# A change to a kernel

A Trainium2 kernel in Tile. Each change is traced through the code before it is run; then its result is given, and at the end why.

## The inputs

From the reference program:

~~~python
D_MODEL = 1024
BATCH = 1
SEQ = 1024
DEPTH = 1
DEC_BATCH = 1
DEC_SEQ = 1024
PAST_LEN = 128
N_MEM = 256
DA_HEADS = 4
DA_DH = D_MODEL // 16
DA_DV = 2 * DA_DH
DA_W = DA_HEADS * DA_DV
CV_W = D_MODEL // 4
CONV_K = 3
MX_HEADS = 4
MX_DH = D_MODEL // 16
MX_W = MX_HEADS * MX_DH
MIX_W = DA_W + CV_W + MX_W
QK_W = 2 * DA_HEADS * DA_DH
SPLITS = (QK_W, QK_W, DA_W, DA_W, CV_W, CV_W, CV_W, CV_W, MX_W, MX_W)
IN_W = sum(SPLITS)
ROPE_THETA = 500000.0
ROT_DIM = DA_DH // 4
Q_BLOCK = 128
ALPHA = (2 * DEPTH) ** 0.25
BETA = (8 * DEPTH) ** -0.25
LN_EPS = 1e-5
kernel_name = "hybrid_diffattn_shortconv_memxattn_encoder"
_first_inputs = setup_inputs
_narrow_inputs = setup_inputs
~~~

The reference program's inputs, by name, type and shape:

~~~text
x_prompt: float32 [1, 1024, 1024]
x_sample: float32 [1, 1024, 1024]
mem_prompt: float32 [1, 256, 1024]
mem_sample: float32 [1, 256, 1024]
in_ln_g: float32 [1024]
in_ln_b: float32 [1024]
w_in: float32 [1, 1024, 3584]
w_mem_kv: float32 [1, 1024, 512]
lam_q1: float32 [1, 64]
lam_k1: float32 [1, 64]
lam_q2: float32 [1, 64]
lam_k2: float32 [1, 64]
subln_g: float32 [1, 128]
conv_w: float32 [1, 3, 256]
w_o: float32 [1, 1024, 1024]
ln_g: float32 [1, 1024]
ln_b: float32 [1, 1024]
~~~

## The kernel

This version passes the check below.

~~~python
import heapq
import math
from contextlib import ExitStack
import numpy as np
import concourse.bass as bass
import concourse.tile as tile
from concourse import mybir
from concourse.masks import make_identity
from concourse._compat import with_exitstack
F32 = mybir.dt.float32
F32R = mybir.dt.float32r
AF = mybir.ActivationFunctionType
ALU = mybir.AluOpType
AX = mybir.AxisListType
PSUM = bass.MemoryType.PSUM
DRAM = bass.MemoryType.DRAM
P = 128
D = 1024
S = 1024
HS = 512
KB = D // P
H = 4
DH = 64
NMEM = 256
ROT = 16
THETA = 500000.0
ALPHA = 2.0 ** 0.25
EPS = 1e-5
LAM_INIT = 0.8 - 0.6 * math.exp(0.0)
QSCALE = DH ** -0.5
Q0, K0, V0, G0 = 0, 512, 1024, 1536
CB, CC, CH, CG = 2048, 2304, 2560, 2816
QM, GM = 3072, 3328
MKV = 3584
LAG = 2200
SETS = (("A", 1), ("B", 1), ("N", 6), ("V", 4), ("G", 4), ("CB", 2), ("CC", 2), ("CH", 2), ("CG", 2),
        ("QM", 2), ("GM", 2), ("MK", 2), ("MV", 2))
TILE = {}
for _n, _c in SETS:
    for _j in range(_c):
        TILE[_n, _j] = len(TILE)
NT = len(TILE)
def column_order():
    hc = np.arange(8)[:, None] * DH
    tiles = []
    for off in (0, ROT // 2):
        x = (hc + off + np.arange(ROT // 2)[None, :]).reshape(-1)
        tiles.append(np.concatenate([Q0 + x, K0 + x]))
    rest = (hc + ROT + np.arange(DH - ROT)[None, :]).reshape(-1)
    tiles.extend(np.concatenate([Q0 + rest, K0 + rest]).reshape(6, P))
    for base, n in ((V0, 4), (G0, 4), (CB, 2), (CC, 2), (CH, 2), (CG, 2), (QM, 2), (GM, 2), (MKV, 4)):
        for j in range(n):
            tiles.append(base + j * P + np.arange(P))
    return np.concatenate(tiles)
def rope_tables():
    inv = (np.float32(THETA) ** (-np.arange(0, ROT, 2, dtype=np.float32) / np.float32(ROT))).astype(np.float32)
    ang = np.arange(S, dtype=np.float32)[:, None] * inv[None, :]
    out = np.zeros((2, P, 2, HS), np.float32)
    for i, f in enumerate((np.cos, np.sin)):
        t = f(ang).astype(np.float32).T
        full = np.tile(t, (16, 1))
        full[:64] *= np.float32(QSCALE)
        out[0, :, i] = full[:, :HS]
        out[1, :, i] = full[:, HS:]
    return out
class Flow:
    def __init__(self):
        self.t, self.n, self.due = 0.0, 0, []
    def pe(self, ns):
        self.t += ns
        while self.due and self.due[0][0] <= self.t:
            heapq.heappop(self.due)[2]()
    def after(self, ns, fn):
        done = []
        def once():
            if not done:
                done.append(True)
                fn()
        self.n += 1
        heapq.heappush(self.due, (self.t + ns, self.n, once))
        return once
    def flush(self):
        while self.due:
            self.t = max(self.t, self.due[0][0])
            heapq.heappop(self.due)[2]()
@with_exitstack
def encoder(ctx, tc, x0, x1, xt1, memt, wt, wo, cols, lam4, rope, ln_rows, y0, y1):
    nc = tc.nc
    X, Y = (x0, x1), (y0, y1)
    fl = Flow()
    after = fl.after
    ctx.enter_context(tc.manual_schedule())
    pool = ctx.enter_context(tc.tile_pool(name="sb", bufs=1))
    dram = ctx.enter_context(tc.tile_pool(name="dr", bufs=1, space=DRAM))
    psS = ctx.enter_context(tc.tile_pool(name="psS", bufs=2, space=PSUM))
    psF = ctx.enter_context(tc.tile_pool(name="psF", bufs=1, space=PSUM))
    psT = ctx.enter_context(tc.tile_pool(name="psT", bufs=1, space=PSUM))
    psO = ctx.enter_context(tc.tile_pool(name="psO", bufs=1, space=PSUM))
    BUFS = dict(wraw=2, wh=2, wl=2, raw=2, kst=3, qraw=2, qd=3, vh=2, vl=2, e0=8, e1=1, tr=2, th=2, tl=2,
                ev=4, gt=2, og=2, sq=1, rb=1, xt=2, r0=4, cu=1, cy=1, small=16)
    def sb(shape, dt, tag, name):
        return pool.tile(shape, dt, tag=tag, name=name, bufs=BUFS.get(tag, 1))
    dma = nc.sync.dma_start
    V, G, A, T = nc.vector, nc.gpsimd, nc.scalar, nc.tensor
    def hi_of(out, x, scale=1.0):
        G.tensor_scalar(out, x, scale, 1.0, op0=ALU.mult, op1=ALU.mult)
    def lo_of(out, x, hi, eng=None):
        (eng or V).tensor_tensor(out, x, hi.bitcast(F32), op=ALU.subtract)
    def flat(t, offset, ap):
        return bass.AP(tensor=t.tensor, offset=t.offset + offset, ap=ap)
    const = {}
    def constants():
        ident = const["ident"] = pool.tile([P, P], F32, name="ident")
        make_identity(nc, ident)
        ones = const["ones"] = pool.tile([P, 1], F32, name="ones")
        G.memset(ones, 1.0)
        mhalf = const["mhalf"] = pool.tile([P, 8], F32, name="mhalf")
        G.memset(mhalf, -0.5)
        ccol = const["ccol"] = pool.tile([P, 32], F32, name="ccol")
        dma(ccol, cols)
        lamt = const["lamt"] = sb([P, 4, DH], F32, "rb", "lamt")
        dma(lamt, flat(lam4, 0, [[0, P], [DH, 4], [1, DH]]))
    def small_constants():
        ccol, lamt = const["ccol"], const["lamt"]
        gain = const["gain"] = pool.tile([P, 1], F32, name="gain")
        V.tensor_scalar(gain, ccol[:, 22:23], 0.5 * (1.0 - LAM_INIT), None, op0=ALU.mult)
        cwh = const["cwh"] = pool.tile([P, 2, 3], F32, name="cwh")
        V.tensor_scalar(cwh, ccol[:, 16:22].rearrange("p (j k) -> p j k", j=2), 0.5, None, op0=ALU.mult)
        lpr = sb([P, 2, DH], F32, "sq", "lpr")
        V.tensor_tensor(lpr[:, 0], lamt[:, 0], lamt[:, 1], op=ALU.mult)
        V.tensor_tensor(lpr[:, 1], lamt[:, 2], lamt[:, 3], op=ALU.mult)
        ls = pool.tile([P, 2], F32, name="ls")
        V.reduce_sum(ls, lpr, axis=AX.X)
        le = pool.tile([P, 2], F32, name="le")
        A.activation(le, ls, AF.Exp)
        lam = pool.tile([P, 1], F32, name="lam")
        V.tensor_scalar(lam, le[:, 0:1], le[:, 1:2], LAM_INIT, op0=ALU.subtract, op1=ALU.add)
        lamneg = const["lamneg"] = pool.tile([P, 1], F32, name="lamneg")
        V.tensor_scalar(lamneg, lam, -1.0, None, op0=ALU.mult)
    def dt_(shape, name):
        return dram.tile(shape, F32, name=name)
    qk_d = [dt_([16, DH, S], f"qk{g}") for g in range(2)]
    g_d = [dt_([H, P, S], f"gate{g}") for g in range(2)]
    qm_d = [dt_([2, P, S], f"qm{g}") for g in range(2)]
    gm_d = [dt_([2, P, S], f"gm{g}") for g in range(2)]
    km_d = dt_([2, P, 2 * NMEM], "km")
    vm_d = dt_([4, P, NMEM], "vm")
    mix_d = [[dt_([KB, P, HS], f"mix{g}_{i}") for i in range(2)] for g in range(2)]
    st_d = dt_([2, S], "st")
    stats = [pool.tile([P, 8, 2], F32, name=f"st{g}") for g in range(2)]
    hT = {}
    def new_hT(half):
        for k in range(KB):
            for n in "hl":
                hT[n, k, half] = sb([P, HS], F32R, f"{n}{k}_{half}", f"hT{n}{k}_{half}")
    def row_stats(g, t, xt):
        st = stats[g]
        bs = sb([P, 2, 6], F32, "small", "bs")
        for j in range(2):
            V.bn_stats(bs[:, j, :], xt[:, j * HS:(j + 1) * HS])
        mv = sb([P, 2], F32, "small", "mv")
        V.bn_aggr(mv, bs)
        ve = sb([P, 1], F32, "small", "ve")
        V.tensor_scalar(ve, mv[:, 1:2], EPS, None, op0=ALU.add)
        V.tensor_scalar(st[:, t, 0:1], mv[:, 0:1], -1.0, None, op0=ALU.mult)
        G.tensor_tensor(st[:, t, 1:2], ve, const["mhalf"][:, 0:1], op=ALU.pow)
    xs = []
    def load_x(t):
        xs.append(sb([P, D], F32, ("kst", "kst", "kst", "qd", "qd", "qd", "cu", "cy")[t], "x"))
        dma(xs[t], X[0][t * P:(t + 1) * P, :])
    def norm_tile(t):
        st = stats[0]
        V.tensor_scalar(xs[t], xs[t], st[:, t, 0:1], st[:, t, 1:2], op0=ALU.add, op1=ALU.mult)
    def norm_transpose(half, kb):
        gcol, bcol = const["ccol"][:, 0:8], const["ccol"][:, 8:16]
        pt = psS.tile([P, S], F32, tag="s", name="pt")[:, 0:HS]
        for i in range(4):
            T.transpose(pt[:, i * P:(i + 1) * P], xs[4 * half + i][:, kb * P:(kb + 1) * P], const["ident"])
        hf = sb([P, HS], F32, "xt", "hf")
        A.activation(hf, pt, AF.Identity, bias=bcol[:, kb:kb + 1], scale=gcol[:, kb:kb + 1])
        hi_of(hT["h", kb, half], hf)
        lo_of(hT["l", kb, half], hf, hT["h", kb, half])
        fl.pe(440)
    def stats_step(t):
        x = sb([P, D], F32, "cu" if t % 2 else "cy", "xs")
        dma(x, X[1][t * P:(t + 1) * P, :])
        def run():
            row_stats(1, t, x)
            if t == 7:
                for i in range(2):
                    after(2000, lambda i=i: dma(flat(st_d, i * S, [[1, P], [P, 8]]), stats[1][:, :, i]))
        after(5000, run)
    def second_norm(half, gap):
        gcol, bcol = const["ccol"][:, 0:8], const["ccol"][:, 8:16]
        rows = sb([P, 2, HS], F32, "cu" if half else "cy", "strow")
        dma(rows, flat(st_d, half * HS, [[0, P], [S, 2], [1, HS]]))
        new_hT(half)
        c = slice(half * HS, half * HS + HS)
        def step(kb):
            x = sb([P, HS], F32, "xt", "xt")
            dma(x, xt1[kb * P:(kb + 1) * P, c])
            hi, lo = hT["h", kb, half], hT["l", kb, half]
            after(2300, lambda: V.tensor_tensor(x, x, rows[:, 0], op=ALU.add))
            after(3000, lambda: V.tensor_tensor(x, x, rows[:, 1], op=ALU.mult))
            after(4100, lambda: A.activation(x, x, AF.Identity, bias=bcol[:, kb:kb + 1], scale=gcol[:, kb:kb + 1]))
            after(4800, lambda: hi_of(hi, x))
            after(5400, lambda: lo_of(lo, x, hi))
        for kb in range(KB):
            after(kb * gap, lambda kb=kb: step(kb))
    raws, split = {}, {}
    def weights_load(key):
        if key not in raws:
            raw = sb([P, D], F32, "wraw", "wraw")
            dma(raw, wt[TILE[key]])
            raws[key] = raw
    def weights_split(key, eng=None):
        if key not in split:
            weights_load(key)
            raw = raws.pop(key)
            wh = sb([P, D], F32R, "wh", "wh")
            wl = sb([P, D], F32R, "wl", "wl")
            hi_of(wh, raw)
            if eng is V:
                after(1500, lambda: lo_of(wl, raw, wh, V))
            else:
                lo_of(wl, raw, wh, G)
            split[key] = wh, wl
    class Fillers:
        def __init__(self, items):
            self.items = items
            self.i = self.k = self.bank = 0
            self.tiles = [(it[0], it[1]) if it[0] not in ("do", "out") else None for it in items]
        def done(self):
            return self.i >= len(self.items)
        def ahead(self, i):
            out = []
            for key in self.tiles[i:]:
                if key is not None and (not out or out[-1] != key):
                    out.append(key)
                if len(out) == 3:
                    break
            return out
        def step(self):
            while not self.done() and self.items[self.i][0] == "do":
                self.items[self.i][1]()
                self.i += 1
            if self.done():
                return False
            name, j, g, half = self.items[self.i]
            if name == "out":
                outs[8 * g + j].passes(half, self.k)
                self.k += 1
                if self.k == KB:
                    self.i += 1
                    self.k = 0
                return True
            key = (name, j)
            if self.k == 0:
                keys = self.ahead(self.i)
                for old in [o for o in split if o not in keys[:2]]:
                    del split[old]
                weights_split(key)
                self.keys = keys
                self.ps = self.next_bank(f"p{name}")
            wh, wl = split[key]
            kb, ps = self.k, self.ps
            k = slice(kb * P, (kb + 1) * P)
            if name in ("MK", "MV"):
                hh, hl = memh[kb][:, 0], memh[kb][:, 1]
            else:
                hh, hl = hT["h", kb, half], hT["l", kb, half]
            T.matmul(ps, wh[:, k], hh, start=kb == 0, stop=False)
            T.matmul(ps, wh[:, k], hl, start=False, stop=False)
            T.matmul(ps, wl[:, k], hh, start=False, stop=kb == KB - 1)
            self.k += 1
            if self.k == 1:
                if len(self.keys) > 1:
                    weights_split(self.keys[1], None if self.tiles[self.i] == self.tiles[self.i - 1] or self.i < n_first else V)
                if len(self.keys) > 2:
                    weights_load(self.keys[2])
            if self.k == KB:
                self.i += 1
                self.k = 0
                EVAC[name](ps, j, g, half)
            fl.pe(650)
            return True
        def next_bank(self, name):
            self.bank ^= 1
            return psF.tile([P, HS], F32, tag=f"f{self.bank}", name=name)
        def side_bank(self, shape, name):
            return psF.tile(shape, F32, tag=f"f{self.bank ^ 1}", name=name)
        def left(self):
            return sum(KB for it in self.items[self.i:] if it[0] != "do") - self.k
    def store(dst, src, ns=1500):
        after(ns, lambda: dma(dst, src))
    rot = {}
    def evac_a(ps, j, g, half):
        cs = sb([P, 2, HS], F32, "raw", "cs")
        dma(cs, rope[half])
        t = [sb([P, HS], F32, "ev", f"rt{i}") for i in range(2)]
        V.tensor_tensor(t[0], ps, cs[:, 0], op=ALU.mult)
        V.tensor_tensor(t[1], ps, cs[:, 1], op=ALU.mult)
        rot["a"] = cs, t
    def evac_b(ps, j, g, half):
        cs, t = rot["a"]
        u = [sb([P, HS], F32, "ev", f"ru{i}") for i in range(2)]
        V.tensor_tensor(u[0], ps, cs[:, 1], op=ALU.mult)
        V.tensor_tensor(u[1], ps, cs[:, 0], op=ALU.mult)
        def join():
            G.tensor_tensor(t[0], t[0], u[0], op=ALU.subtract)
            G.tensor_tensor(t[1], u[1], t[1], op=ALU.add)
            for i in range(2):
                store(qk_d[g][:, 48 + 8 * i:56 + 8 * i, half * HS:half * HS + HS], t[i], 2500)
        after(1500, join)
    def evac_n(ps, j, g, half):
        s = sb([P, HS], F32, "ev", "qks")
        A.activation(s, ps, AF.Copy, scale=QSCALE if j < 3 else 1.0)
        r, i = 0, j // 3
        while r < P:
            n, o = divmod((j % 3) * P + r, 48)
            cnt = min(48 - o, P - r)
            store(qk_d[g][8 * i + n, o:o + cnt, half * HS:half * HS + HS], s[r:r + cnt, :])
            r += cnt
    vhl = {}
    def evac_v(ps, j, g, half):
        s = sb([P, HS], F32, "ev", "vs")
        A.activation(s, ps, AF.Copy)
        if half == 0:
            vhl[g, j] = (sb([P, 8, P], F32R, "vh", "vh"), sb([P, 8, P], F32R, "vl", "vl"))
        vh, vl = (t[:, 4 * half:4 * half + 4, :] for t in vhl[g, j])
        def turn():
            pt = fillers.side_bank([P, 4, P], "pvt")
            for i in range(4):
                T.transpose(pt[:, i, :], s[:, i * P:(i + 1) * P], const["ident"])
            A.activation(vh, pt, AF.Copy)
            lo_of(vl, pt, vh)
            fl.pe(440)
        extra.append((fl.t + 3000, turn))
    def silu2(out, ps):
        th = sb([P, HS], F32, "ev", "tanh")
        A.activation(th, ps, AF.Tanh, scale=0.5)
        V.scalar_tensor_tensor(out, th, 1.0, ps, op0=ALU.add, op1=ALU.mult)
    def evac_gate(dst):
        def go(ps, j, g, half):
            s = sb([P, HS], F32, "ev", "gs")
            silu2(s, ps)
            store(dst[g][j, :, half * HS:half * HS + HS], s, 2500)
        return go
    def evac_qm(ps, j, g, half):
        s = sb([P, HS], F32, "ev", "qms")
        A.activation(s, ps, AF.Copy, scale=QSCALE)
        store(qm_d[g][j, :, half * HS:half * HS + HS], s)
    cv = {}
    def evac_cc(ps, j, g, half):
        s = sb([P, HS], F32, "ev", "ccs")
        A.activation(s, ps, AF.Copy)
        cv["c", half] = s
    def evac_ch(ps, j, g, half):
        if half == 0:
            cv["u"] = sb([P, S + 2], F32, "cu", "u")
            G.memset(cv["u"][:, 0:1], 0.0)
            G.memset(cv["u"][:, S + 1:S + 2], 0.0)
        u = cv["u"]
        V.tensor_tensor(u[:, 1 + half * HS:1 + half * HS + HS], ps, cv["c", half], op=ALU.mult)
        if half == 1:
            y = cv["y"] = sb([P, S], F32, "cy", "yc")
            cwh = const["cwh"]
            G.tensor_scalar(y, u[:, 0:S], cwh[:, j, 0:1], 1.0, op0=ALU.mult, op1=ALU.mult)
            for k in (1, 2):
                for i in range(2):
                    c = slice(i * HS, i * HS + HS)
                    after(1500 * (2 * k + i), lambda c=c, k=k: V.scalar_tensor_tensor(
                        y[:, c], u[:, k + c.start:k + c.stop], cwh[:, j, k:k + 1], y[:, c], op0=ALU.mult, op1=ALU.add))
    def evac_cb(ps, j, g, half):
        y = cv["y"][:, half * HS:half * HS + HS]
        V.tensor_tensor(y, ps, y, op=ALU.mult)
    def evac_cg(ps, j, g, half):
        s2 = sb([P, HS], F32, "ev", "s2")
        silu2(s2, ps)
        y = cv["y"]
        def join():
            G.tensor_tensor(s2, s2, y[:, half * HS:half * HS + HS], op=ALU.mult)
            store(mix_d[g][half][4 + j], s2, 2000)
        after(2000, join)
    memh = []
    def load_mem(kb):
        raw = sb([P, HS], F32, ("th", "tl", "og", "gt")[kb % 4], "mraw")
        dma(raw, memt[kb])
        memh.append([sb([P, 2, HS], F32R, "e0", "memh"), raw])
    def split_mem(kb):
        t, raw = memh[kb]
        A.activation(t[:, 0], raw, AF.Copy)
        lo_of(t[:, 1], raw, t[:, 0])
        memh[kb] = t
    def evac_mk(ps, j, g, half):
        s = sb([P, HS], F32, "ev", "mks")
        A.activation(s, ps, AF.Copy)
        store(km_d[j], s)
    def evac_mv(ps, j, g, half):
        s = sb([P, HS], F32, "ev", "mvs")
        A.activation(s, ps, AF.Copy)
        def turn():
            pt = fillers.side_bank([P, 4, P], "pmt")
            for i in range(4):
                T.transpose(pt[:, i, :], s[:, i * P:(i + 1) * P], const["ident"])
            o = sb([P, 4, P], F32, "ev", "mvo")
            A.activation(o, pt, AF.Copy)
            fl.pe(440)
            store(vm_d.rearrange("t p c -> p t c")[:, :, j * P:(j + 1) * P], o)
        extra.append((fl.t + 2000, turn))
    EVAC = dict(A=evac_a, B=evac_b, N=evac_n, V=evac_v, G=evac_gate(g_d), CB=evac_cb, CC=evac_cc, CH=evac_ch,
                CG=evac_cg, QM=evac_qm, GM=evac_gate(gm_d), MK=evac_mk, MV=evac_mv)
    extra = []
    def run_extra(force=False):
        while extra and (force or 4 <= fillers.k):
            due = min(extra, key=lambda x: x[0])
            if not force and due[0] > fl.t:
                return
            extra.remove(due)
            due[1]()
    class Job:
        def __init__(self, g, h, half):
            self.g, self.h, self.half = g, h, half
            self.mem = h is None
            self.t = {}
            self.tiles, self.qd, self.k, self.late, self.fresh = [], {}, None, [], []
        def load_keys(self):
            g, h = self.g, self.h
            if self.mem:
                self.kraw = sb([P, 4, NMEM], F32, "raw", "kmraw")
                for i in range(2):
                    dma(self.kraw[i * DH:(i + 1) * DH],
                        flat(km_d, g * NMEM, [[2 * NMEM, DH], [DH * 2 * NMEM, 4], [1, NMEM]]))
                self.vraw = sb([P, 2, NMEM], F32, "raw", "vmraw")
                dma(self.vraw, vm_d[2 * g:2 * g + 2].rearrange("t p c -> p t c"))
            else:
                self.kraw = []
                for c in range(2):
                    raw = sb([P, S], F32, "raw", "kraw")
                    dma(raw, flat(qk_d[g], (8 + 2 * h + c) * DH * S, [[0, 2], [S, DH], [1, S]]))
                    self.kraw.append(raw)
        def split_keys(self, c):
            if self.mem:
                if c == 0:
                    ks = sb([P, 4, NMEM], F32R, "kst", "kmst")
                    hi_of(ks, self.kraw)
                    raw = self.kraw
                    self.fresh.append(after(LAG, lambda: lo_of(ks[64:128], raw[64:128], ks[64:128], G)))
                    self.k = [ks]
                else:
                    v = sb([P, 8, 2, DH], F32R, "kst", "vmst")
                    raw = self.vraw.rearrange("p t (h d) -> p (t h) d", d=DH)
                    hi_of(v[:, :, 0, :], raw)
                    self.late.append(after(LAG, lambda: lo_of(v[:, :, 1, :], raw, v[:, :, 0, :])))
                    self.k.append(v)
            else:
                if c == 0:
                    self.k = []
                ks = sb([P, S], F32R, "kst", "kst")
                raw = self.kraw[c]
                hi_of(ks, raw)
                self.fresh.append(after(LAG, lambda: lo_of(ks[64:128, :], raw[64:128, :], ks[64:128, :], G)))
                self.k.append(ks)
        def load_q(self, i):
            if self.mem:
                raw = sb([P, 4, P], F32, "qraw", "qmraw")
                for r in range(2):
                    dma(raw[r * DH:(r + 1) * DH],
                        flat(qm_d[self.g], self.half * HS + i * P, [[S, DH], [DH * S, 4], [1, P]]))
            else:
                raw = sb([P, HS], F32, "qraw", "qraw")
                dma(raw, flat(qk_d[self.g], (2 * self.h + i) * DH * S + self.half * HS, [[0, 2], [S, DH], [1, HS]]))
            self.qd[i] = raw
        def split_q(self, i):
            raw = self.qd[i]
            qd = sb([P, 2] + list(raw.shape[1:]), F32R, "qd", "qd")
            hi_of(qd[:, 0], raw)
            self.fresh.append(after(LAG, lambda: lo_of(qd[:, 1], raw, qd[:, 0], V if self.mem else G)))
            self.qd[i] = qd
        def load_gates(self):
            self.gt = []
            for p in range(2 if self.mem else 1):
                gt = sb([P, HS], F32, "gt", "gt")
                src = gm_d[self.g][p] if self.mem else g_d[self.g][self.h]
                dma(gt, src[:, self.half * HS:self.half * HS + HS])
                self.gt.append(gt)
        def score(self, qt, c):
            ps = psS.tile([P, S], F32, tag="s", name="ps")
            while self.fresh:
                self.fresh.pop(0)()
            if self.mem:
                for h in range(H):
                    for t in range(2):
                        T.matmul(ps[:, h * NMEM:(h + 1) * NMEM], self.qd[qt][:, t, h, :], self.k[0][:, h, :],
                                 start=t == 0, stop=t == 1)
                mx = sb([P, 4], F32, "small", "mxm")
                V.tensor_reduce(mx, ps.rearrange("p (h m) -> p h m", h=4), AX.X, ALU.max, negate=True)
                e = sb([P, S], F32, "e0", "em")
                sm = sb([P, 4], F32, "small", "smm")
                for h in range(H):
                    s = slice(h * NMEM, (h + 1) * NMEM)
                    A.activation(e[:, s], ps[:, s], AF.Exp, bias=mx[:, h:h + 1], accum_out=sm[:, h:h + 1])
                r = sb([P, 4], F32, "small", "rm")
                def norm():
                    V.reciprocal(r, sm)
                    for h in range(H):
                        s = slice(h * NMEM, (h + 1) * NMEM)
                        G.tensor_scalar(e[:, s], e[:, s], r[:, h:h + 1], 1.0, op0=ALU.mult, op1=ALU.mult)
                self.late.append(after(2500, norm))
                self.tiles.append(e)
                fl.pe(900)
                return
            if c == 0 and qt == 0:
                self.r0 = sb([P, 4], F32, "r0", "r0")
            if c == 0:
                self.sm = sb([P, 2], F32, "small", "sm")
                self.mx = sb([P, 2], F32, "small", "mx")
                self.e = []
            for j in range(2):
                for t in range(2):
                    T.matmul(ps[:, j * HS:j * HS + HS], self.qd[c][:, t, qt * P:(qt + 1) * P],
                             self.k[c][:, j * HS:j * HS + HS], start=t == 0, stop=t == 1)
            mx, sm = self.mx, self.sm
            V.tensor_reduce(mx[:, c:c + 1], ps, AX.X, ALU.max, negate=True)
            ec = sb([P, S], F32, f"e{c}", f"e{c}")
            A.activation(ec, ps, AF.Exp, bias=mx[:, c:c + 1], accum_out=sm[:, c:c + 1])
            self.e.append(ec)
            if c == 1:
                e = self.e
                r = sb([P, 2], F32, "small", "r")
                def combine():
                    st = sb([P, 1], F32, "small", "ssum")
                    V.reciprocal(r, sm)
                    V.tensor_scalar(st, sm[:, 0:1], r[:, 1:2], const["lamneg"], op0=ALU.mult, op1=ALU.mult)
                    V.tensor_copy(self.r0[:, qt:qt + 1], r[:, 0:1])
                    V.scalar_tensor_tensor(e[0], e[1], st, e[0], op0=ALU.mult, op1=ALU.add)
                self.late.append(after(2500, combine))
                self.tiles.append(e[0])
            fl.pe(860)
        def turn(self, u):
            while self.late:
                self.late.pop(0)()
            pt = psT.tile([P, HS], F32, tag="t", name="pt")
            for i in range(4):
                T.transpose(pt[:, i * P:(i + 1) * P], self.tiles[i][:, u * P:(u + 1) * P], const["ident"])
            tr = sb([P, HS], F32, "tr", "tr")
            A.activation(tr, pt, AF.Copy)
            th = sb([P, HS], F32R, "th", "th")
            tl = sb([P, HS], F32R, "tl", "tl")
            self.t[u] = th, tl
            def halves():
                hi_of(th, tr)
                self.t[u] = th, tl, after(900, lambda: lo_of(tl, tr, th))
            self.t[u] = th, tl, after(1400, halves)
            fl.pe(440)
        def av(self, u):
            while len(self.t[u]) > 2:
                th, tl, fn = self.t[u]
                self.t[u] = th, tl
                fn()
            th, tl = self.t.pop(u)
            if self.mem:
                h, kb = u // 2, u % 2
                if kb == 0:
                    self.po = psO.tile([P, HS], F32, tag="o", name="po")
                v = self.k[1][:, kb * 4 + h].rearrange("p s d -> p (s d)")
                T.matmul(self.po, v, th, start=kb == 0, stop=False)
                T.matmul(self.po, v, tl, start=False, stop=kb == 1)
                if kb == 1:
                    self.end_mem(h)
                fl.pe(432)
            else:
                if u == 0:
                    self.po = psO.tile([P, HS], F32, tag="o", name="po")
                vh, vl = vhl[self.g, self.h]
                T.matmul(self.po, vh[:, u, :], th, start=u == 0, stop=False)
                T.matmul(self.po, vl[:, u, :], th, start=False, stop=False)
                T.matmul(self.po, vh[:, u, :], tl, start=False, stop=u == 7)
                fl.pe(648)
                if u == 7:
                    self.end_head()
        def end_mem(self, h):
            po, p, r0 = self.po, h // 2, (h % 2) * DH
            bot = sb([DH, HS], F32, "sq", "bot")
            A.activation(bot, po[DH:P, :], AF.Copy)
            if h % 2 == 0:
                self.og = sb([P, HS], F32, "og", "ogm")
            og = self.og
            V.tensor_tensor(og[r0:r0 + DH, :], po[0:DH, :], bot, op=ALU.add)
            if h % 2 == 1:
                gt = self.gt[p]
                V.scalar_tensor_tensor(og, og, 0.5, gt, op0=ALU.mult, op1=ALU.mult)
                store(mix_d[self.g][self.half][6 + p], og)
        def end_head(self):
            po = self.po
            self.sq = sb([P, HS], F32, "sq", "sq")
            A.activation(self.sq, po, AF.Square)
            self.og = sb([P, HS], F32, "og", "og")
            V.scalar_tensor_tensor(self.og, po, const["gain"], self.gt[0], op0=ALU.mult, op1=ALU.mult)
            extra.append((fl.t + 5000, self.rms))
        def rms(self):
            pr = fillers.side_bank([P, 4], "pr")
            for i in range(4):
                T.matmul(pr[:, i:i + 1], self.sq[:, i * P:(i + 1) * P], const["ones"], start=True, stop=True)
            ms, r0 = sb([P, 4], F32, "small", "ms"), self.r0
            V.scalar_tensor_tensor(ms, pr, 1.0 / P, r0, op0=ALU.mult, op1=ALU.mult)
            rs = sb([P, 4], F32, "small", "rs")
            G.tensor_tensor(ms, ms, r0, op=ALU.mult)
            G.tensor_scalar(ms, ms, 1.0, EPS, op0=ALU.mult, op1=ALU.add)
            G.tensor_tensor(ms, ms, const["mhalf"][:, 0:4], op=ALU.pow)
            G.tensor_tensor(rs, ms, r0, op=ALU.mult)
            g, h, half, og = self.g, self.h, self.half, self.og
            rd = dram.tile([4, P], F32, name=f"rd{g}_{h}_{half}")
            rb = sb([P, HS], F32, "rb", "rb")
            def back():
                dma(rd.rearrange("i p -> p i"), rs)
                dma(rb, flat(rd, 0, [[0, P], [1, HS]]))
            after(1500, back)
            def fin():
                G.tensor_tensor(og, og, rb, op=ALU.mult)
                store(mix_d[g][half][h], og)
            after(8000, fin)
            fl.pe(100)
    def job_steps(job, before, nxt):
        prev, prev2 = before
        out = []
        def add(*fns):
            out.append([f for f in fns if f])
        def pf(fn, *a):
            return lambda: fn(*a)
        def av(j, u):
            return pf(j.av, u) if j else None
        def tu(u):
            return pf(prev.turn, u) if prev else None
        new_head = nxt and not (nxt.g == job.g and nxt.h == job.h)
        for s in range(4):
            if job.mem:
                sc = [[pf(job.score, s, 0)], []]
                if s < 3:
                    sc[0].append(pf(job.split_q, s + 1))
                    if s < 2:
                        sc[0].append(pf(job.load_q, s + 2))
            else:
                sc = [[pf(job.score, s, c)] for c in range(2)]
            if s == 1:
                if prev:
                    sc[0].append(prev.load_gates)
                if nxt and new_head:
                    sc[0].append(nxt.load_keys)
            if s == 2 and nxt:
                sc[1].append(pf(nxt.load_q, 0))
                sc[1].append(pf(nxt.load_q, 1))
                if new_head:
                    sc[1].append(pf(nxt.split_keys, 0))
            if s == 3 and nxt:
                sc[0].append(pf(nxt.split_q, 0))
                if new_head:
                    sc[1].append(pf(nxt.split_keys, 1))
                else:
                    sc[1].append(lambda: setattr(nxt, "k", job.k))
                if not nxt.mem:
                    sc[1].append(pf(nxt.split_q, 1))
            for i in range(2):
                u = 2 * s + i
                add(*sc[i])
                add(av(prev2, 6 + i) if s == 0 else av(prev, u - 2), tu(u))
        return [x for x in out if x]
    def run(steps, until):
        total = fillers.left() - sum(KB for it in fillers.items[until:] if it[0] != "do")
        done = 0
        for n, step in enumerate(steps):
            for fn in step:
                fn()
            while done < total * (n + 1) // len(steps):
                fillers.step()
                done += 1
                run_extra()
        run_extra(True)
    W = {}
    def load_wo(n, gap):
        def step(kb):
            raw = sb([P, HS], F32, "ev" if n else "xt", "woraw")
            dma(raw, wo[kb * P:(kb + 1) * P, n * HS:(n + 1) * HS])
            wh = sb([P, HS], F32R, f"h{kb}_{n}", f"woh{kb}_{n}")
            wl = sb([P, HS], F32R, f"l{kb}_{n}", f"wol{kb}_{n}")
            W[kb, n] = wh, wl
            def split():
                hi_of(wh, raw)
                after(1200, lambda: lo_of(wl, raw, wh))
            after(2500, split)
        for kb in range(KB):
            after(kb * gap, lambda kb=kb: step(kb))
    W["rows"] = []
    def load_rows():
        i = len(W["rows"])
        for tag in ("wh", "wl"):
            r = sb([P, D], F32, tag, f"lnrow{i}")
            dma(r, flat(ln_rows, len(W["rows"]) * D, [[0, P], [1, D]]))
            W["rows"].append(r)
    class Out:
        def __init__(self, g, t):
            self.g, self.t = g, t
        def load(self):
            g, t = self.g, self.t
            self.mr = sb([P, KB, P], F32, "wraw", "mraw")
            dma(self.mr, mix_d[g][t // 4].rearrange("k p c -> p k c")[:, :, (t % 4) * P:(t % 4 + 1) * P])
            self.xt = sb([P, D], F32, ("raw", "raw", "cu", "cy", "e1", "kst", "e0", "e0")[t] if g == 0 else "e0", "xr")
            dma(self.xt, X[g][t * P:(t + 1) * P, :])
        def prepare(self):
            tags = ("e1", "kst") if (self.g, self.t) == (0, 1) else ("vh", "vl")
            self.mh = sb([P, KB, P], F32R, tags[0], "mixh")
            hi_of(self.mh, self.mr)
            self.ml = sb([P, KB, P], F32R, tags[1], "mixl")
            self.late = after(1500, lambda: lo_of(self.ml, self.mr, self.mh))
        def residual(self):
            xt, st = self.xt, stats[self.g]
            ag, ab = W["rows"][0:2]
            G.tensor_scalar(xt, xt, st[:, self.t, 0:1], st[:, self.t, 1:2], op0=ALU.add, op1=ALU.mult)
            after(1000, lambda: V.tensor_tensor(xt, xt, ag, op=ALU.mult))
            after(2000, lambda: G.tensor_tensor(xt, xt, ab, op=ALU.add))
        def passes(self, n, kb):
            if kb == 0:
                self.ps = fillers.next_bank("pout")
                self.late()
            wh, wl = W[kb, n]
            for ti, (a, b) in enumerate(((self.mh, wh), (self.mh, wl), (self.ml, wh))):
                T.matmul(self.ps, a[:, kb, :], b, start=kb == 0 and ti == 0, stop=kb == KB - 1 and ti == 2)
            if kb == KB - 1:
                c = slice(n * HS, n * HS + HS)
                V.tensor_tensor(self.xt[:, c], self.ps, self.xt[:, c], op=ALU.add)
                if n == 0:
                    self.bs = sb([P, 2, 6], F32, "small", "bso")
                V.bn_stats(self.bs[:, n, :], self.xt[:, c])
                if n == 1:
                    self.finish()
            fl.pe(650)
        def finish(self):
            lg, lb = W["rows"][2:4]
            mv = sb([P, 2], F32, "small", "mvo")
            V.bn_aggr(mv, self.bs)
            ve = sb([P, 1], F32, "small", "veo")
            G.tensor_scalar(ve, mv[:, 1:2], 1.0, EPS, op0=ALU.mult, op1=ALU.add)
            G.tensor_tensor(ve, ve, const["mhalf"][:, 0:1], op=ALU.pow)
            y = self.xt
            for n in range(2):
                c = slice(n * HS, n * HS + HS)
                V.scalar_tensor_tensor(y[:, c], self.xt[:, c], mv[:, 0:1], lg[:, c], op0=ALU.subtract, op1=ALU.mult)
            for n in range(2):
                c = slice(n * HS, n * HS + HS)
                V.scalar_tensor_tensor(y[:, c], y[:, c], ve, lb[:, c], op0=ALU.mult, op1=ALU.add)
                dst = Y[self.g][self.t * P:(self.t + 1) * P, c]
                if self.g == 0 and self.t < 4:
                    store(dst, y[:, c], 5000)
                else:
                    A.dma_start(dst, y[:, c])
    def items(g, names, halves):
        return [(n.rstrip("0123456789"), int(n.lstrip("ABCGHKMNQV") or 0), g, half)
                for n in names.split() for half in halves]
    first = "A B N0 N3 V0"
    last = "QM0 QM1 GM0 GM1 G3"
    both = (0, 1)
    plan = [
        [(0, "N1 N4", both)], [(0, "N2 N5 V1", both)], [(0, "G1 CC0 CH0", both)], [(0, "CB0 CG0 V2", both)],
        [(0, "G2 CC1 CH1", both)], [(0, "CB1 CG1 V3", both)], [(0, last, (0,))], [(0, last, (1,))],
        [(1, first, (0,)), (1, first, (1,))], [(1, "G0 N1", both)],
        [(1, "N4 N2", both)], [(1, "N5 V1", both)], [(1, "G1 CC0 CH0", both)], [(1, "CB0 V2", both)],
        [(1, "CG0 G2", both)], [(1, "CC1 CH1 V3", both)], [(1, "QM0 QM1 G3", both)],
        [(1, "GM0 GM1 CB1 CG1", (0,))], [(1, "GM0 GM1 CB1 CG1", (1,))],
    ]
    its = [("MK", 0, 0, 0), ("MK", 1, 0, 0), ("MV", 0, 0, 0), ("MV", 1, 0, 0)]
    its += items(0, first, (0,)) + items(0, first + " G0", (1,)) + items(0, "G0", (0,))
    n_first = len(its)
    until = []
    for group in plan:
        for g, names, halves in group:
            its += items(g, names, halves)
        until.append(len(its))
    outs = [Out(g, t) for g in range(2) for t in range(8)]
    def start_out():
        outs[0].load()
        outs[1].load()
        after(4000, outs[0].prepare)
    def rows_out():
        load_rows()
        after(3000, lambda: [G.tensor_scalar(r, r, ALPHA, 1.0, op0=ALU.mult, op1=ALU.mult) for r in W["rows"][:2]])
        after(4000, outs[0].residual)
    def ahead(t, what, ns=0):
        def go():
            for w in what.split():
                after(ns, getattr(outs[t], w)) if ns else getattr(outs[t], w)()
        return ("do", go)
    n_last = len(its) - 1
    its[n_last:] = [("do", rows_out), its[n_last], ("do", load_rows), ("do", outs[1].prepare), ("do", lambda: load_wo(1, 1200))]
    its[n_last - 1:n_last - 1] = [("do", lambda: after(1500, start_out))]
    its += [("out", 0, 0, 0), ahead(1, "residual"), ("out", 1, 0, 0)]
    until[-1] = len(its)
    its += [ahead(2, "load"), ("out", 0, 0, 1), ahead(2, "prepare residual", 3500), ahead(3, "load"), ("out", 1, 0, 1)]
    for t in range(2, 16):
        its += [("out", t % 8, t // 8, 0)]
        if t < 15:
            its += [ahead(t + 1, "prepare residual")]
        if t < 14:
            its += [ahead(t + 2, "load")]
        its += [("out", t % 8, t // 8, 1)]
        if t == 3:
            until.append(len(its))
    fillers = Fillers(its)
    early = []
    jobs = [Job(g, h, half) for g in range(2) for h in (0, 1, 2, 3, None) for half in range(2)]
    weights_load(("MK", 0))
    for kb in range(KB):
        load_mem(kb)
    weights_load(("MK", 1))
    constants()
    for t in range(4):
        load_x(t)
    weights_split(("MK", 0))
    for kb in range(KB):
        split_mem(kb)
    weights_split(("MK", 1))
    new_hT(0)
    new_hT(1)
    small_constants()
    for t in range(8):
        if t > 3:
            after(2500 + 1500 * (t - 4), lambda t=t: load_x(t))
        at = 2500 + 1600 * t if t < 4 else 20500 + 1800 * (t - 4)
        after(at, lambda t=t: row_stats(0, t, xs[t]))
        after(at + 1700, lambda t=t: norm_tile(t))
    for kb in range(KB):
        early.append((11000 + 900 * kb, lambda kb=kb: norm_transpose(0, kb)))
    for kb in range(KB):
        early.append((31000 + 1700 * kb, lambda kb=kb: norm_transpose(1, kb)))
    while fillers.i < n_first:
        fillers.step()
        run_extra()
        while early and early[0][0] <= fl.t:
            early.pop(0)[1]()
        if fillers.k == 4 and fillers.i == n_first - 3:
            jobs[0].load_keys()
            jobs[0].load_q(0)
            jobs[0].load_q(1)
        if fillers.k == 6 and fillers.i == n_first - 2:
            for c in range(2):
                jobs[0].split_keys(c)
                jobs[0].split_q(c)
    before = [None, None]
    for n, job in enumerate(jobs):
        if n < 2:
            for i in range(4):
                after(1000 + 8000 * i, lambda t=4 * n + i: stats_step(t))
        if n in (7, 8):
            second_norm(n - 7, 3300)
        if n == 18:
            load_wo(0, 2500)
        run(job_steps(job, before, jobs[n + 1] if n + 1 < len(jobs) else None), until[n])
        before = [job, before[0]]
    last_job = jobs[-1]
    last_job.load_gates()
    for u in range(10):
        if u < 2:
            before[1].av(6 + u)
        else:
            last_job.av(u - 2)
        if u < 8:
            last_job.turn(u)
        for k in range(4):
            fillers.step()
    while not fillers.done():
        fillers.step()
    fl.flush()
def kernel(x_prompt, x_sample, mem_prompt, mem_sample, in_ln_g, in_ln_b, w_in, w_mem_kv,
           lam_q1, lam_k1, lam_q2, lam_k2, subln_g, conv_w, w_o, ln_g, ln_b):
    import concourse.bacc as bacc
    from concourse.bass_utils import run_bass_kernel_spmd
    def a(v):
        return np.asarray(v)
    w = np.concatenate([a(w_in)[0], a(w_mem_kv)[0]], axis=1)
    wt = w[:, column_order()].reshape(KB, P, NT, P).transpose(2, 1, 0, 3).reshape(NT, P, KB * P)
    memt = np.concatenate([a(mem_prompt)[0].T, a(mem_sample)[0].T], axis=1).reshape(KB, P, 2 * NMEM)
    cols = np.zeros((P, 32), np.float32)
    cols[:, 0:8] = a(in_ln_g).reshape(KB, P).T
    cols[:, 8:16] = a(in_ln_b).reshape(KB, P).T
    cols[:, 16:22] = a(conv_w)[0].reshape(3, 2, P).transpose(2, 1, 0).reshape(P, 6)
    cols[:, 22] = a(subln_g)[0]
    lam4 = np.concatenate([a(lam_q1), a(lam_k1), a(lam_q2), a(lam_k2)], axis=0)
    ln_rows = np.stack([a(in_ln_g), a(in_ln_b), a(ln_g).reshape(-1), a(ln_b).reshape(-1)])
    arrays = {
        "x0": a(x_prompt)[0], "x1": a(x_sample)[0], "xt1": a(x_sample)[0].T, "memt": memt, "wt": wt,
        "wo": a(w_o)[0], "cols": cols, "lam4": lam4, "rope": rope_tables(), "ln_rows": ln_rows,
    }
    arrays = {f"in_{n}": np.ascontiguousarray(v) for n, v in arrays.items()}
    nc = bacc.Bacc("TRN2", target_bir_lowering=False, num_devices=1, dynamic_dma_scratch_size=1024)
    args = [nc.dram_tensor(n, v.shape, mybir.dt.from_np(v.dtype), kind="ExternalInput").ap() for n, v in arrays.items()]
    args += [nc.dram_tensor(f"out_{i}", (S, D), F32, kind="ExternalOutput").ap() for i in range(2)]
    with tile.TileContext(nc) as tc:
        encoder(tc, *args)
    r = run_bass_kernel_spmd(nc, [arrays], core_ids=[0])
    return tuple(r.results[0][f"out_{i}"].reshape(1, S, D) for i in range(2))
~~~

## The check

Each version is built for the chip and then run in the instruction-level simulator with its race detector on. The run must end, and the outputs must be finite and agree with the reference within bounds. A version can fail by a data race, a semaphore race, a deadlock, NaN or inf, wrong values, a read of memory that it has not written, or a refusal by the build. The simulator fills memory that was never written with NaN and refuses most reads of bytes that still belong to an earlier tile. Tile gives a tile its slot at its first write; tiles of one tag take their slots in the order in which the code first writes them, while other ready work may be reordered; a deadlock over slots is found when the kernel is built.

## Change 1, to the kernel above

~~~diff
--- before.py
+++ after.py
@@ -33,6 +33,7 @@
 QM, GM = 3072, 3328
 MKV = 3584
 LAG = 2200
+VS = 2
 SETS = (("A", 1), ("B", 1), ("N", 6), ("V", 4), ("G", 4), ("CB", 2), ("CC", 2), ("CH", 2), ("CG", 2),
         ("QM", 2), ("GM", 2), ("MK", 2), ("MV", 2))
 TILE = {}
@@ -140,6 +141,7 @@
     def dt_(shape, name):
         return dram.tile(shape, F32, name=name)
     qk_d = [dt_([16, DH, S], f"qk{g}") for g in range(2)]
+    v_d = [dt_([8, P, 4 * P], f"v{g}") for g in range(2)]
     g_d = [dt_([H, P, S], f"gate{g}") for g in range(2)]
     qm_d = [dt_([2, P, S], f"qm{g}") for g in range(2)]
     gm_d = [dt_([2, P, S], f"gm{g}") for g in range(2)]
@@ -229,17 +231,21 @@
         def __init__(self, items):
             self.items = items
             self.i = self.k = self.bank = 0
-            self.tiles = [(it[0], it[1]) if it[0] not in ("do", "out") else None for it in items]
+            self.tiles = [[] if it[0] in ("do", "out") else
+                          [(it[0], 2 * it[1]), (it[0], 2 * it[1] + 1)] if it[0] in ("V", "MV") else [it[:2]]
+                          for it in items]
         def done(self):
             return self.i >= len(self.items)
-        def ahead(self, i):
+        def ahead(self):
             out = []
-            for key in self.tiles[i:]:
-                if key is not None and (not out or out[-1] != key):
-                    out.append(key)
-                if len(out) == 3:
+            for i in range(self.i, len(self.items)):
+                keys = self.tiles[i]
+                for key in keys[1:] if i == self.i and self.k >= 6 and len(keys) > 1 else keys:
+                    if key not in out:
+                        out.append(key)
+                if len(out) > 2:
                     break
-            return out
+            return out[:3]
         def step(self):
             while not self.done() and self.items[self.i][0] == "do":
                 self.items[self.i][1]()
@@ -254,26 +260,41 @@
                     self.i += 1
                     self.k = 0
                 return True
-            key = (name, j)
-            if self.k == 0:
-                keys = self.ahead(self.i)
+            key = name, j
+            two = name in ("V", "MV")
+            if self.k == 0 or two and self.k == 6:
+                keys = self.ahead()
                 for old in [o for o in split if o not in keys[:2]]:
                     del split[old]
-                weights_split(key)
+                weights_split(keys[0])
                 self.keys = keys
-                self.ps = self.next_bank(f"p{name}")
-            wh, wl = split[key]
+                if self.k == 0:
+                    self.ps = self.next_bank(f"p{name}")
             kb, ps = self.k, self.ps
-            k = slice(kb * P, (kb + 1) * P)
-            if name in ("MK", "MV"):
-                hh, hl = memh[kb][:, 0], memh[kb][:, 1]
+            def operands(kb):
+                if name in ("MK", "MV"):
+                    return memh[kb][:, 0], memh[kb][:, 1]
+                i = half // 2 if two else half
+                return hT["h", kb, i], hT["l", kb, i]
+            if two:
+                o = ps[:, kb // 4 * 2 * P:(kb // 4 + 1) * 2 * P]
+                q = (2 * half + kb // 4) % 4 * P
+                for b in (kb % 4 * 2, kb % 4 * 2 + 1):
+                    wh, wl = split[name, 2 * j + b // 4]
+                    hh, hl = (x[:, q:q + P] for x in operands(b))
+                    k = slice(b % 4 * 2 * P, (b % 4 + 1) * 2 * P)
+                    T.matmul(o, hh, wh[:, k], start=b == 0, stop=False)
+                    T.matmul(o, hh, wl[:, k], start=False, stop=False)
+                    T.matmul(o, hl, wh[:, k], start=False, stop=b == KB - 1)
             else:
-                hh, hl = hT["h", kb, half], hT["l", kb, half]
-            T.matmul(ps, wh[:, k], hh, start=kb == 0, stop=False)
-            T.matmul(ps, wh[:, k], hl, start=False, stop=False)
-            T.matmul(ps, wl[:, k], hh, start=False, stop=kb == KB - 1)
+                k = slice(kb * P, (kb + 1) * P)
+                wh, wl = split[key]
+                hh, hl = operands(kb)
+                T.matmul(ps, wh[:, k], hh, start=kb == 0, stop=False)
+                T.matmul(ps, wh[:, k], hl, start=False, stop=False)
+                T.matmul(ps, wl[:, k], hh, start=False, stop=kb == KB - 1)
             self.k += 1
-            if self.k == 1:
+            if self.k == 1 or two and self.k == 7:
                 if len(self.keys) > 1:
                     weights_split(self.keys[1], None if self.tiles[self.i] == self.tiles[self.i - 1] or self.i < n_first else V)
                 if len(self.keys) > 2:
@@ -321,21 +342,11 @@
             cnt = min(48 - o, P - r)
             store(qk_d[g][8 * i + n, o:o + cnt, half * HS:half * HS + HS], s[r:r + cnt, :])
             r += cnt
-    vhl = {}
-    def evac_v(ps, j, g, half):
+    def evac_v(ps, j, g, pair):
         s = sb([P, HS], F32, "ev", "vs")
         A.activation(s, ps, AF.Copy)
-        if half == 0:
-            vhl[g, j] = (sb([P, 8, P], F32R, "vh", "vh"), sb([P, 8, P], F32R, "vl", "vl"))
-        vh, vl = (t[:, 4 * half:4 * half + 4, :] for t in vhl[g, j])
-        def turn():
-            pt = fillers.side_bank([P, 4, P], "pvt")
-            for i in range(4):
-                T.transpose(pt[:, i, :], s[:, i * P:(i + 1) * P], const["ident"])
-            A.activation(vh, pt, AF.Copy)
-            lo_of(vl, pt, vh)
-            fl.pe(440)
-        extra.append((fl.t + 3000, turn))
+        ps3 = s.rearrange("p (t c) -> p t c", t=2)
+        store(v_d[g].rearrange("t p c -> p t c")[:, 2 * pair:2 * pair + 2, j * 2 * P:(j + 1) * 2 * P], ps3)
     def silu2(out, ps):
         th = sb([P, HS], F32, "ev", "tanh")
         A.activation(th, ps, AF.Tanh, scale=0.5)
@@ -396,18 +407,10 @@
         s = sb([P, HS], F32, "ev", "mks")
         A.activation(s, ps, AF.Copy)
         store(km_d[j], s)
-    def evac_mv(ps, j, g, half):
+    def evac_mv(ps, j, g, pair):
         s = sb([P, HS], F32, "ev", "mvs")
         A.activation(s, ps, AF.Copy)
-        def turn():
-            pt = fillers.side_bank([P, 4, P], "pmt")
-            for i in range(4):
-                T.transpose(pt[:, i, :], s[:, i * P:(i + 1) * P], const["ident"])
-            o = sb([P, 4, P], F32, "ev", "mvo")
-            A.activation(o, pt, AF.Copy)
-            fl.pe(440)
-            store(vm_d.rearrange("t p c -> p t c")[:, :, j * P:(j + 1) * P], o)
-        extra.append((fl.t + 2000, turn))
+        store(vm_d.rearrange("t p c -> p t c")[:, 2 * pair:2 * pair + 2, :], s.rearrange("p (t c) -> p t c", t=2))
     EVAC = dict(A=evac_a, B=evac_b, N=evac_n, V=evac_v, G=evac_gate(g_d), CB=evac_cb, CC=evac_cc, CH=evac_ch,
                 CG=evac_cg, QM=evac_qm, GM=evac_gate(gm_d), MK=evac_mk, MV=evac_mv)
     extra = []
@@ -418,6 +421,7 @@
                 return
             extra.remove(due)
             due[1]()
+    vhl = {}
     class Job:
         def __init__(self, g, h, half):
             self.g, self.h, self.half = g, h, half
@@ -477,6 +481,12 @@
             hi_of(qd[:, 0], raw)
             self.fresh.append(after(LAG, lambda: lo_of(qd[:, 1], raw, qd[:, 0], V if self.mem else G)))
             self.qd[i] = qd
+        def load_values(self):
+            raw = sb([P, 8, P], F32, "raw", "vraw")
+            dma(raw, v_d[self.g].rearrange("t p c -> p t c")[:, :, self.h * P:(self.h + 1) * P])
+            vh, vl = vhl[self.g, self.h] = sb([P, 8, P], F32R, "vh", "vh"), sb([P, 8, P], F32R, "vl", "vl")
+            after(4500, lambda: hi_of(vh, raw))
+            after(6500, lambda: lo_of(vl, raw, vh))
         def load_gates(self):
             self.gt = []
             for p in range(2 if self.mem else 1):
@@ -647,6 +657,8 @@
                     sc[0].append(prev.load_gates)
                 if nxt and new_head:
                     sc[0].append(nxt.load_keys)
+            if s == VS and job.half == 0 and not job.mem:
+                sc[0].append(job.load_values)
             if s == 2 and nxt:
                 sc[1].append(pf(nxt.load_q, 0))
                 sc[1].append(pf(nxt.load_q, 1))
@@ -756,19 +768,20 @@
     def items(g, names, halves):
         return [(n.rstrip("0123456789"), int(n.lstrip("ABCGHKMNQV") or 0), g, half)
                 for n in names.split() for half in halves]
-    first = "A B N0 N3 V0"
+    first = "A B N0 N3"
     last = "QM0 QM1 GM0 GM1 G3"
-    both = (0, 1)
+    both, pairs = (0, 1), (0, 1, 2, 3)
     plan = [
-        [(0, "N1 N4", both)], [(0, "N2 N5 V1", both)], [(0, "G1 CC0 CH0", both)], [(0, "CB0 CG0 V2", both)],
-        [(0, "G2 CC1 CH1", both)], [(0, "CB1 CG1 V3", both)], [(0, last, (0,))], [(0, last, (1,))],
+        [(0, "V0", (2, 3)), (0, "N1 N4", both)], [(0, "N2 N5", both)], [(0, "G1 CC0 CH0", both)],
+        [(0, "CB0 CG0", both)], [(0, "V1", pairs)],
+        [(0, "G2 CC1 CH1", both)], [(0, "CB1 CG1", both), (0, last, (0,))], [(0, last, (1,))],
         [(1, first, (0,)), (1, first, (1,))], [(1, "G0 N1", both)],
-        [(1, "N4 N2", both)], [(1, "N5 V1", both)], [(1, "G1 CC0 CH0", both)], [(1, "CB0 V2", both)],
-        [(1, "CG0 G2", both)], [(1, "CC1 CH1 V3", both)], [(1, "QM0 QM1 G3", both)],
+        [(1, "V0", pairs), (1, "N4", both)], [(1, "N2 N5", both)], [(1, "G1 CC0 CH0", both)], [(1, "CB0", both)],
+        [(1, "V1", pairs)], [(1, "CG0 G2", both)], [(1, "CC1 CH1 QM0 QM1 G3", both)],
         [(1, "GM0 GM1 CB1 CG1", (0,))], [(1, "GM0 GM1 CB1 CG1", (1,))],
     ]
-    its = [("MK", 0, 0, 0), ("MK", 1, 0, 0), ("MV", 0, 0, 0), ("MV", 1, 0, 0)]
-    its += items(0, first, (0,)) + items(0, first + " G0", (1,)) + items(0, "G0", (0,))
+    its = [("MK", 0, 0, 0), ("MK", 1, 0, 0), ("MV", 0, 0, 0), ("MV", 0, 0, 1)]
+    its += items(0, first, (0,)) + items(0, first + " G0", (1,)) + items(0, "G0", (0,)) + items(0, "V0", (0, 1))
     n_first = len(its)
     until = []
     for group in plan:
@@ -877,6 +890,11 @@
         return np.asarray(v)
     w = np.concatenate([a(w_in)[0], a(w_mem_kv)[0]], axis=1)
     wt = w[:, column_order()].reshape(KB, P, NT, P).transpose(2, 1, 0, 3).reshape(NT, P, KB * P)
+    for name, base in (("V", V0), ("MV", MKV + 2 * P)):
+        for j in range(dict(SETS)[name]):
+            c = base + j // 2 * 2 * P
+            part = w[j % 2 * HS:j % 2 * HS + HS, c:c + 2 * P]
+            wt[TILE[name, j]] = part.reshape(4, P, 2 * P).transpose(1, 0, 2).reshape(P, KB * P)
     memt = np.concatenate([a(mem_prompt)[0].T, a(mem_sample)[0].T], axis=1).reshape(KB, P, 2 * NMEM)
     cols = np.zeros((P, 32), np.float32)
     cols[:, 0:8] = a(in_ln_g).reshape(KB, P).T
~~~

### Trace

**1. Inventory.**
- `VS = 2`: a step constant.
- `v_d`: DRAM tiles `[8, P, 512]`, one per `g`.
- `self.tiles` and `ahead`: two weight tiles per V/MV item, with the first dropped when `k >= 6`.
- `step`: V/MV now use activations as stationary operand and weights as moving operand, `[P,256]` output in half a bank. Re-split at `k == 6`/`7`.
- `evac_v`, `evac_mv`: transposes gone. Tag "ev" to `v_d`/`vm_d`.
- `load_values`: tags "raw", "vh", "vl".
- `job_steps`: calls it at `s == VS`, `half == 0`.
- `plan`, `its`: V items moved and given pairs.
- Host: V and MV weight tiles repacked.

**2. Weight keys.** For V0, `k=0`: keys are `(V,0),(V,1),next`. (V,0) is split, and at `k==1` `weights_split(self.keys[1]...)` splits (V,1). At `k=2`, `b = 4,5` needs `split["V",1]`, already emitted. At `k=4`, `b=0,1` returns to (V,0), still present. At `k=6`, `b=4,5` needs (V,1); `ahead` drops (V,0) from the current item. If another pair follows, the list is `(V,1),(V,0),next`, so both survive. After the last pair it is `(V,1),N1,...`; (V,0) had its last use at `k=5`, and N1 takes its slot in two-deep "wh". No KeyError and no slot cycle appears.

**3. Matmul shapes and flags.** `T.matmul(o, hh, wh[:, k])`: `hh` is `[128,128]`, `wh[:, k]` is `[128,256]`, `o` is `[128,256]`, for `kb//4 = 0` columns 0-255 and for 1 columns 256-511. Six matmuls per trip over four trips cover b=0..7. The second group's `start` clears the bank's written-bits. As the Trainium skill's PSUM page states, this clears bits and not data, and the first group is already complete. The first 256 columns therefore keep their sums.

**4. Indices.** Pair 0: q = 0, 128 in half 0. Pair 1: 256, 384. Pair 3: `(6 + kb//4) % 4` gives 256, 384 in `half // 2 = 1`. For MV, pair 0 and pair 1 cover the 512 memory rows. Tile `2*pair + kb//4` matches `v_d[..., 2*pair:2*pair+2, ...]`.

**5. Host packing.** For V, tile j holds rows `j%2*512 ...` and 256 columns from `j//2*256`. The kernel reads block `b%4` of width 256 in tile `2*j + b//4`. K rows `b*128` agree. `(P, 1024)` fits the `wt` row. For MV, `MKV + 2 * P` is the start of the value columns. This agrees.

**6. Tag slots.** "raw" has 2 slots: `load_values` takes one at s=2 of a half-0 job, and the next key loads come at s=1 of the half-1 job, after the `lo_of` delay. "vh"/"vl" have 2: head h+2 is allocated four jobs after head h, whose last `av` runs two jobs after its first score. No cycle shows.

**7. Who writes `v_d` before `load_values`?** Emission order decides this, because a dependency exists only on a write already traced. `until` has 19 entries from `plan` plus one for `t == 3`, matching 20 jobs. Each `run` starts with all items up to `until[n-1]` finished and spreads its own.

Job 0 (g0, h0, half 0): V0 pairs 0,1 precede `n_first`; pairs 2,3 open `plan[0]`. `prev` is None, so the empty turn/av lists are filtered, leaving 8 step lists. s=2, i=0 is list 4. The total is 16 + 32 = 48 fillers, so 48*4//8 = 24 are done beforehand. Both pairs ended at filler 16, and eight further fillers (5200 ns) outlast the 1500 ns store delay. The whole of head 0 is written. Job 2 (h1) uses the same V0 output, also complete.

**8. Job 4 (g0, h2, half 0).** Head 2 takes columns 256:384, which come only from V1 (`j = 1`). Where is V1? `plan[0]` is V0 N1 N4, `plan[1]` is N2 N5, `plan[2]` is G1 CC0 CH0, `plan[3]` is CB0 CG0, `plan[4]` is `(0, "V1", pairs)`. None of V1 is computed before job 4. Its total is 4*8 = 32 fillers. With `prev` and `prev2` present there are 16 step lists, four per s. `sc[0]` of s=2 is list 8. Before it, `done < total * (n + 1) // len(steps)` with n=7 gives 32*8//16 = 16.

Sixteen fillers complete pairs 0 and 1. Pair 1's store is due 1500 ns after its evacuation; the filler's 650 and the 860 of the score preceding `load_values` sum to 1510, so that one is just issued. Pairs 2 and 3 have not issued a matmul.

`load_values` nevertheless executes `dma(raw, v_d[self.g]...[:, :, self.h * P:(self.h + 1) * P])` over all eight token tiles. Tiles 4-7 at columns 256:384 have no earlier writer: `evac_v` is the only writer of `v_d`, and V0 writes columns 0:256. The later stores become writes after this read and cannot supply it.

**9. Can something hold the load back?** The DMA is called immediately in the step list, without `after`. Only the hi/lo split is delayed (4500 and 6500), and it reads the SBUF copy. So half of what the load reads for `raw` is never-written DRAM bytes, which the simulator fills with NaN.

**10. Other group.** Job 10 (g1, h0): total is 32 + 16 = 48, at list 8 there are 24 done, so pair 3 of V0 is missing. Job 14 repeats job 4's case with `plan[14]`. These come later in time.

**11. Remaining places.** `evac_mv` stores into `vm_d` before `n_first`, and the memory jobs load far later. CC0/CH0, CB0, CG0 keep their order for `cv["y"]`. `second_norm(0)` starts at job 7, after the half-0 work in `plan[6]`. None of these fails.

**12. Weighing.** The job 4 load reads DRAM rows that no earlier instruction wrote, on every schedule, since trace order fixes it. It precedes the faults in jobs 10 and 14. The forecast is a read of never-written memory; the same fault could instead be reported as NaN when the bytes reach the split.

Verdict before the run: it reads memory that it has not written, or goes out of bounds (chance of passing: 4 in 100).

### Result

The version produced NaN or inf.

~~~text
NonfiniteError: v0_76 has 65536 nan elements, 50%
~~~

## Trying a fix

Step 8 found this: 65536 NaN of 131072, the 50% in `v0_76`, fit job 4's four unwritten token tiles. `load_values` must follow the last V store: half 1, `s == 0` supplies that for jobs 4, 10 and 14. Job 10 also reads `(V,1)`'s `wl` before its delayed `lo_of`.

~~~diff
--- before.py
+++ after.py
@@ -34,5 +34,5 @@
 MKV = 3584
 LAG = 2200
-VS = 2
+VS = 0
 SETS = (("A", 1), ("B", 1), ("N", 6), ("V", 4), ("G", 4), ("CB", 2), ("CC", 2), ("CH", 2), ("CG", 2),
         ("QM", 2), ("GM", 2), ("MK", 2), ("MV", 2))
@@ -297,5 +297,5 @@
             if self.k == 1 or two and self.k == 7:
                 if len(self.keys) > 1:
-                    weights_split(self.keys[1], None if self.tiles[self.i] == self.tiles[self.i - 1] or self.i < n_first else V)
+                    weights_split(self.keys[1], None if two or self.tiles[self.i] == self.tiles[self.i - 1] or self.i < n_first else V)
                 if len(self.keys) > 2:
                     weights_load(self.keys[2])
@@ -487,5 +487,5 @@
             vh, vl = vhl[self.g, self.h] = sb([P, 8, P], F32R, "vh", "vh"), sb([P, 8, P], F32R, "vl", "vl")
             after(4500, lambda: hi_of(vh, raw))
-            after(6500, lambda: lo_of(vl, raw, vh))
+            after(6000, lambda: lo_of(vl, raw, vh))
         def load_gates(self):
             self.gt = []
@@ -658,5 +658,5 @@
                 if nxt and new_head:
                     sc[0].append(nxt.load_keys)
-            if s == VS and job.half == 0 and not job.mem:
+            if s == VS and job.half == 1 and not job.mem:
                 sc[0].append(job.load_values)
             if s == 2 and nxt:
~~~

The last V1 store is due at 1500 and issued at 650 + 860 = 1510, before the load. Job 13 is tightest: `load_keys` comes 6496 after the load and the first `av` 7146, so `lo_of` at 6000 precedes both. Job 10 issues three fillers, so its third would read `wl` at 1300 against 1500; the `two` test makes that split immediate. The narrow 10 and a slot cycle in "raw" remain the risks, and weigh little. Chance of passing: 84 in 100.

The patched version produced NaN or inf.

~~~text
NonfiniteError: gate1_79 has 65536 nan elements, 100%
~~~

### A second try, on top of the first

The first fault is gone; another that it hid shows. `gate1_79` is `g_d[1]`, and 65536 is 128*512: one whole `load_gates` read, unwritten. `evac_gate(g_d)` for G2 of group 1 runs in `plan[15]`, job 15, behind CG0: its half 0 ends at filler 24. Job 15 calls `prev.load_gates` for job 14 at `s == 1`, list 4, after 32*4//16 = 8 fillers. The change set this off by giving `plan[14]` to V1 and moving "CG0 G2" one job later. A repair must finish G2 before job 15. Putting G2 first in `plan[15]` falls short: evacuated in filler 8, its store is due at 2500, against 650 + 860 = 1510. Moving it to `plan[13]`, behind CB0, supplies the store. Group 0 has G2 first among 48 fillers and is in time.

~~~diff
--- before.py
+++ after.py
@@ -777,6 +777,6 @@
         [(0, "G2 CC1 CH1", both)], [(0, "CB1 CG1", both), (0, last, (0,))], [(0, last, (1,))],
         [(1, first, (0,)), (1, first, (1,))], [(1, "G0 N1", both)],
-        [(1, "V0", pairs), (1, "N4", both)], [(1, "N2 N5", both)], [(1, "G1 CC0 CH0", both)], [(1, "CB0", both)],
-        [(1, "V1", pairs)], [(1, "CG0 G2", both)], [(1, "CC1 CH1 QM0 QM1 G3", both)],
+        [(1, "V0", pairs), (1, "N4", both)], [(1, "N2 N5", both)], [(1, "G1 CC0 CH0", both)], [(1, "CB0 G2", both)],
+        [(1, "V1", pairs)], [(1, "CG0", both)], [(1, "CC1 CH1 QM0 QM1 G3", both)],
         [(1, "GM0 GM1 CB1 CG1", (0,))], [(1, "GM0 GM1 CB1 CG1", (1,))],
     ]
~~~

G2 is now evacuated and stored a whole job before its first load. Job 13 grows to 32 fillers and job 15 shrinks to 16, so job 15 takes over the tight count: `lo_of` at 6000 still precedes `load_keys` at 6496 and the first `av` at 7146. CB0, CG0, CH1 keep their order over `cv["y"]`, and CB0 still comes after the convolution's last step at 7500. G3, GM and QM are written a job before their loads. A further hidden fault remains possible. Chance of passing: 86 in 100.

The patched version passed the check.

The pass confirms for the simulator that values and `G2` are stored before their loads; the patched version was not run on a chip. It cures both faults and gives up loading values in a head's first half. The `two` test and the 6000 were never run alone. "A repair must finish G2 before job 15" is false: half 0's store has only to precede that load. The margin 1510 against 1500 stays thin for jobs 5 and 15.

## Why change 1 failed

A read depends only on writes traced before it. The rule comes from the code: a store handed to `after` is traced when it falls due, so a load placed at a fixed step must be counted against the filler trips and the store's delay. Before the change, `evac_v` put values straight into the SBUF tiles of `vhl`, with no load of values to place. The second fault falls under the same rule: moving a group by one job moves its gate stores, while `load_gates` stays at its step. A chip would be harmed too: it would load stale DRAM bytes as values (not run).

The trace in hindsight. The fault was forecast rightly. The verdict named a read of never-written memory and the run reported NaN, which step 12 had allowed for; step 12 placed that report at the split, while the message names the DRAM tile that the load reads. Step 8 decided it.

Step 6 is false: "whose last `av` runs two jobs after its first score". Head 0 is first scored in job 0, and job 1's last `av` runs as `prev2` in job 3 at `s == 0`, three jobs later; job 4's allocation still follows.

Step 2 falls short in job 10. There (V,1)'s `lo_of` is due 1500 after the first trip, and list 0 emits three trips, so the third reads `wl` at 1300. No run tested this alone.

Step 10's further faults, in jobs 10 and 14, were not what the failing run reported; the patched version loads those values in jobs 11 and 15. Steps 10 and 11 missed `G2` of g1, which the first try's run then showed. The patched version's pass also supports the packing and index steps for the simulator.

To carry over. When a change routes a value through DRAM and reads it at a fixed step of a job, or moves work between jobs, count the filler trips and store delays traced before each load, for every head and group, and check that every slice the load covers has already been stored.
